# A change to a kernel

A Trainium2 kernel in Tile for eight cores. Each change is traced through the code before it is run; then its result is given, and at the end why.

## The inputs

From the reference program:

~~~python
D_MODEL = 1024
BATCH = 1
SEQ = 1024
DEPTH = 1
CTX_LEN = 256
GRID_W = 64
ATTN_HEADS = 4
ATTN_HEAD_DIM = 64
ATTN_V_DIM = 2 * ATTN_HEAD_DIM
ATTN_QK_W = ATTN_HEADS * 2 * ATTN_HEAD_DIM
ATTN_V_W = ATTN_HEADS * ATTN_V_DIM
CONV_W = 512
CONV_K = 3
MIX_W = ATTN_V_W + CONV_W
PROJ_W = 2 * ATTN_QK_W + ATTN_V_W + 3 * CONV_W
Q_BLOCK = 128
ROPE_BASE = 10000.0
ROT_AXIS = ATTN_HEAD_DIM // 2
N_EXPERTS = 16
CAP_FACTOR = 2
D_EXPERT = 1024
EPS = 1e-6
kernel_name = "hybrid_diffattn_shortconv_ecmoe_dit"
_drawn_inputs = setup_float32
def setup_float32(seed: int = 0) -> dict:
    key = jax.random.key(0)
    ks = jax.random.split(key, 24)
    f32 = jnp.float32
    nrm = lambda k, shape, s: jax.random.normal(k, shape, f32) * s
    gain = lambda k: 1.0 + 0.05 * jax.random.normal(k, (DEPTH, D_MODEL), f32)
    return {
        "x": nrm(ks[0], (BATCH, SEQ, D_MODEL), 1.0),
        "c": nrm(ks[1], (BATCH, D_MODEL), 1.0),
        "ctx": nrm(ks[2], (BATCH, CTX_LEN, D_MODEL), 1.0),
        "c_ctx": nrm(ks[3], (D_MODEL,), 1.0),
        "w_ada": nrm(ks[4], (DEPTH, D_MODEL, 6 * D_MODEL), 0.5 * D_MODEL ** -0.5),
        "b_ada": nrm(ks[5], (DEPTH, 6 * D_MODEL), 0.01),
        "norm_pre_mix": gain(ks[6]),
        "norm_post_mix": gain(ks[7]),
        "norm_pre_ffn": gain(ks[8]),
        "norm_post_ffn": gain(ks[9]),
        "w_in": nrm(ks[10], (DEPTH, D_MODEL, PROJ_W), D_MODEL ** -0.5),
        "conv_w": nrm(ks[11], (DEPTH, CONV_K, CONV_W), CONV_K ** -0.5),
        "lambda_q1": nrm(ks[12], (DEPTH, ATTN_HEAD_DIM), 0.1),
        "lambda_k1": nrm(ks[13], (DEPTH, ATTN_HEAD_DIM), 0.1),
        "lambda_q2": nrm(ks[14], (DEPTH, ATTN_HEAD_DIM), 0.1),
        "lambda_k2": nrm(ks[15], (DEPTH, ATTN_HEAD_DIM), 0.1),
        "subln_g": 1.0 + 0.05 * jax.random.normal(ks[16], (DEPTH, ATTN_V_DIM), f32),
        "w_out": nrm(ks[17], (DEPTH, MIX_W, D_MODEL), MIX_W ** -0.5),
        "w_router": nrm(ks[18], (DEPTH, D_MODEL, N_EXPERTS), D_MODEL ** -0.5),
        "w_gate": nrm(ks[19], (DEPTH, N_EXPERTS, D_MODEL, D_EXPERT), D_MODEL ** -0.5),
        "w_up": nrm(ks[20], (DEPTH, N_EXPERTS, D_MODEL, D_EXPERT), D_MODEL ** -0.5),
        "w_down": nrm(ks[21], (DEPTH, N_EXPERTS, D_EXPERT, D_MODEL), D_EXPERT ** -0.5),
    }
def setup_float32(seed=0):
    import zlib
    import numpy as np
    out = dict(_drawn_inputs(seed))
    spreads = {}
    factors = {'norm_post_ffn': 3.813,
     'lambda_q1': 2.726,
     'lambda_q2': 8.0,
     'lambda_k2': 3.059,
     'subln_g': 3.413}
    for name, (base, spread) in spreads.items():
        noise = np.random.default_rng([zlib.crc32(name.encode()), seed]).standard_normal(out[name].shape)
        drawn = base * np.exp(spread * noise) if base else spread * noise
        out[name] = __import__('jax').numpy.asarray(drawn.astype(out[name].dtype))
    for name, factor in factors.items():
        out[name] = (out[name] * factor).astype(out[name].dtype)
    return out
def setup_inputs():
    return {k: jnp.asarray(v).astype(jnp.bfloat16) for k, v in setup_float32(0).items()}
~~~

## The kernel

This version passes the check below. Parts that the changes do not touch are left out, as marked.

~~~python
import math
import numpy as np
from concourse.libnrt import PhysicalAddress
from concourse.replica_groups import get_dma_mask_from_physical, logical_to_physical_core_id
from concourse import mybir, bass
dt = mybir.dt
AX = mybir.AxisListType.X
ALU = mybir.AluOpType
AF = mybir.ActivationFunctionType
BF, FH, F32 = dt.bfloat16, dt.float16, dt.float32
M8 = ("core_a", "core_b", "hbm")
M4 = ("core_a", "core_b")
EPS = 1e-6
def input_shard_spec():
    return {
        "w_gate": (None, M8, None, None),
        "w_up": (None, M8, None, None),
        "w_down": (None, M8, None, None),
        "w_ada": (None, None, M8),
        "b_ada": (None, M8),
        "conv_w": (None, None, M4),
    }
def _consts():
    p = np.arange(128)
    ident = np.eye(128)
    R = np.zeros((128, 128))
    for m in range(128):
# ... lines 28 to 33 left out
    iota = np.tile(np.arange(128) - 1000.0, (128, 1))
# ... lines 35 to 38 left out
    c16 = np.concatenate([ident, R, tri, ones, iota, mask, np.tile(np.array([0.0, 1.0, 1.0, 0.0]), (128, 1))], 1).astype(np.float16)
    rows = 16
    row = np.repeat(np.arange(rows), 64).astype(np.float64)
    col = np.tile(np.arange(64), rows).astype(np.float64)
# ... lines 43 to 48 left out
    E = np.zeros((48, 16, 128))
# ... lines 50 to 53 left out
def kernel(tc, ins, outs):
    nc = tc.nc
    out = outs[0]
    G = [list(range(8))]
    V, S, P, T, D = nc.vector, nc.scalar, nc.gpsimd, nc.tensor, nc.sync
# ... lines 59 to 62 left out
    def after(late, early):
        tc.add_manual_dep(late.ins, early.ins.name, mybir.DependencyInfo(mybir.DependencyClass.Sync, mybir.DependencyReason.DATA),
                          reason="issue order")
# ... lines 66 to 68 left out
    with tc.sbuf_pool(name="sb", bufs=1) as sb, tc.sbuf_pool(name="wk", bufs=2) as wk, \
            tc.psum_pool(name="pa", bufs=2) as pa, tc.psum_pool(name="pb", bufs=2) as pb, \
            tc.psum_pool(name="pc", bufs=2) as pc:
        def A(name):
            return pa.tile([128, 1024], F32, name=name, tag="a")
        def B(name):
            return pb.tile([128, 512], F32, name=name, tag="b")
        def C(name):
            return pc.tile([128, 512], F32, name=name, tag="c")
        vec = sb.tile([32, 128], BF, name="vec")
        V.memset(vec[:], 0.0)
        s2t = sb.tile([128, 8192], BF, name="s2t", tag="s2")
        wada = s2t[:, 0:6144].rearrange("p (k n) -> p k n", k=8)
        xcT = s2t[:, 6144:8192].rearrange("p (k n) -> p k n", k=8)
        c16 = sb.tile([128, 648], FH, name="c16")
        S.preload_act_table_set("silu_and_others")
        S.dma_start(out=vec[0:8, :], in_=ins["c"][0, :].rearrange("(k p) -> k p", p=128))
        S.dma_start(out=vec[8:16, :], in_=ins["c_ctx"][:].rearrange("(k p) -> k p", p=128))
        S.dma_start(out=vec[16:22, :], in_=ins["b_ada"][0, :].rearrange("(k p) -> k p", p=128))
        S.dma_start(out=vec[22:30, :], in_=ins["norm_pre_mix"][0, :].rearrange("(k p) -> k p", p=128))
# ... lines 89 to 93 left out
        xown = sb.tile([128, 1024], BF, name="xown")
# ... lines 95 to 97 left out
        vecb = sb.tile([32, 128], BF, name="vecb")
        P.memset(vecb[:], 0.0)
        def load_vecb():
            D.dma_start(out=vecb[0:8, :], in_=ins["norm_pre_ffn"][0, :].rearrange("(k p) -> k p", p=128))
            D.dma_start(out=vecb[8:9, :], in_=ins["subln_g"][:, :])
            D.dma_start(out=vecb[9:17, :], in_=ins["norm_post_mix"][0, :].rearrange("(k p) -> k p", p=128))
            D.dma_start(out=vecb[17:25, :], in_=ins["norm_post_ffn"][0, :].rearrange("(k p) -> k p", p=128))
            D.dma_start(out=vecb[25:28, :], in_=ins["conv_w"][0, :, :])
        lam4 = sb.tile([128, 4, 64], BF, name="lam4")
        xn = sb.tile([128, 10, 1024], BF, name="xn", tag="s1")
        wraw = sb.tile([128, 8, 6, 128], BF, name="wraw", tag="s3")
        wi = ins["w_in"][0].rearrange("(k p) (s n) -> p k s n", p=128, n=512)
        def load_x(i):
            return D.dma_start(out=xn[:, i:i + 2], in_=ins["x"][0, i * 128:(i + 2) * 128, :].rearrange("(i p) d -> p i d", p=128))
        def load_w(s):
            return D.dma_start(out=wraw[:, :, s, :], in_=wi[:, :, s, bass.ds(h * 128, 128)])
# ... lines 114 to 118 left out
        cs = sb.tile([128, 2, 1088], FH, name="cs", tag="cmp")
# ... lines 120 to 130 left out
        e48 = sb.tile([48, 256], FH, name="e48")
        D.dma_start(out=e48[:], in_=e48_d[:, bass.ds(pid * 256, 256)])
        wr = sb.tile([128, 8, 16], BF, name="wr")
        D.dma_start(out=wr[:], in_=ins["w_router"][0].rearrange("(k p) e -> p k e", p=128))
        wo = sb.tile([128, 8, 1024], BF, name="wo", tag="s7")
# ... lines 136 to 139 left out
        def load_experts(group, gate=None):
            for nm, e, k0, k1 in group:
                if (nm, e) not in wts:
                    lst, tag = {"w_gate": (wg, (None, "s3")), "w_up": (wu, (None, "s4")), "w_down": (wd, ("s2", "s5"))}[nm]
                    wts[nm, e] = sb.tile([128, 8, 1024], BF, name=f"{nm}{e}", tag=tag[e] or f"{nm}{e}")
# ... lines 145 to 154 left out
        ones_t = sb.tile([128, 128], FH, name="ones_t")
        P.memset(ones_t[:], 1.0)
        ident, Rm, tri, ones, iota, mask = (c16[:, 0:128], c16[:, 128:256], c16[:, 256:384], ones_t[:],
                                            c16[:, 512:640], c16[:, 640:644])
        identb = sb.tile([128, 128], BF, name="identb")
        V.tensor_copy(identb[:], ident)
        epst = sb.tile([128, 1], F32, name="epst")
        V.memset(epst[:], EPS)
        onesb = sb.tile([128, 1], BF, name="onesb")
        P.memset(onesb[:], 1.0)
        def rms_rstd(dst, ms, w=1):
            m = sb.tile([128, w], F32, name=f"ms{nc_[0]}")
            nc_[0] += 1
            S.activation(m[:], ms, AF.Ln, bias=epst[:])
            return S.activation(dst, m[:], AF.Exp, scale=-0.5)
        nc_ = [0]
        def warm(n, rhs=None):
            pw = A("pw")
            for i in range(n):
                i_ = T.matmul(pw[:, 0:512], lhsT=identb[:], rhs=xn[:, 0, 0:512] if rhs is None else rhs, start=True, stop=True)
            return i_
        pv = B("pv")
        pvb = pv[:].bitcast(BF)[:, 0:16]
        T.transpose(pvb, vec[0:16, :], identb[0:16, 0:16])
        csil = sb.tile([128, 2, 8], FH, name="csil")
        i_silu = S.activation(csil[:].rearrange("p a b -> p (a b)"), pvb, AF.Silu)
        after(S.preload_act_table_set("natural_log_exp_and_others"), i_silu)
        pv2 = B("pv2")
        pv2b = pv2[:].bitcast(BF)[:, 0:32]
        T.transpose(pv2b, vec[:], identb[0:32, 0:32])
        cols = sb.tile([128, 64], F32, name="cols")
        V.tensor_copy(cols[:, 0:30], pv2b[:, 0:30])
        pm = B("pm")
        for k in range(8):
# ... lines 189 to 194 left out
        pay = sb.tile([128, 14], F32, name="pay")
        V.memset(pay[:, 13:14], 0.0)
        junk = sb.tile([128, 1024], BF, name="junk")
        S.activation(junk[:], xown[:], AF.Square, scale=1 / 32, accum_out=pay[:, 12:13])
        V.tensor_tensor(pay[:, 0:12].rearrange("p (j v) -> p j v", v=2), pm[:, 0:12].rearrange("p (j v) -> p j v", v=2),
                        cols[:, 16:22].unsqueeze(2).broadcast_to([128, 6, 2]), op=ALU.add)
        modr = sb.tile([128, 8, 14], F32, name="modr")
        with tc.collective(replica_groups=G, shared_outs=[modr[:]], sems=1) as cc:
            inc = cc.remote_dma_broadcast_einops(modr[:], pay[:], remote_sem=cc.sems[0], repeat="R p f -> S p R f")
            cc.wait_inc(cc.sems[0], inc, acquire=[modr[:]])
        xT = sb.tile([128, 8, 1092], BF, name="xT", tag="s4")
# ... lines 206 to 208 left out
        def xpose(i):
            pt = B(f"xt{i}") if i % 2 == 0 or i > 7 else C(f"xt{i}")
            xps[i] = pt[:].bitcast(BF).rearrange("p (k t) -> p k t", k=8)
            for k in range(8):
                T.transpose(xps[i][:, k, :], xn[:, i, k * 128:(k + 1) * 128], identb[:])
        def xevac(i):
            dst = xT[:, :, 1 + i * 128:1 + (i + 1) * 128] if i < 8 else xcT[:, :, (i - 8) * 128:(i - 7) * 128]
            if i % 2 == 0:
                V.tensor_copy(dst, xps[i])
            else:
                S.copy(dst, xps[i])
        s5t = sb.tile([128, 8192], FH, name="s5t", tag="s5")
        wp = s5t[:, 0:6144].rearrange("p (s k n) -> p s k n", k=8, s=6)
        wc = s5t[:, 6144:8192].rearrange("p (s k n) -> p s k n", k=8, s=2)
        wr2 = wraw[:].rearrange("p k s n -> p s k n")
        def scale_pool(dst, src, v, halves=2, k0=0):
            for a_ in range(halves):
                n_ = dst.shape[1] // halves
                ks = slice(a_ * n_, (a_ + 1) * n_)
                i_ = P.tensor_tensor(dst[:, ks], src[:, ks], s1[:, k0 + ks.start:k0 + ks.stop, v:v + 1].broadcast_to([128, n_, 128]), op=ALU.mult)
                if pscale:
                    after(i_, pscale[-1])
                pscale.append(i_)
# ... lines 232 to 245 left out
        bias = sb.tile([128, 12], F32, name="bias")
        def bias_cols(secs):
            pbias = B("pbias")
            for s in secs:
                for k in range(8):
                    T.matmul(pbias[:, 2 * s:2 * s + 2], lhsT=wr2[:, s, k], rhs=shv[:, k, :],
                             start=s == secs[0] and k == 0, stop=k == 7, skip_group_check=True)
            lo, hi = 2 * min(secs), 2 * max(secs) + 2
            def done():
                V.tensor_copy(bias[:, lo:hi], pbias[:, lo:hi])
            return done
        def view(t_, off, w):
            return t_[:, bass.ds(off, 1024)].rearrange("p (c t) -> p c t", t=128)[:, :, 0:w]
        P0 = par * 64
        mod = sb.tile([128, 8, 12], F32, name="mod")
        mv = mod[:].rearrange("p r (j v) -> p (r j) v", v=2)
        ss = sb.tile([128, 10], F32, name="ss")
        rstd = sb.tile([128, 10], F32, name="rstd")
        s1 = sb.tile([128, 8, 2], F32, name="s1v")
        shv = sb.tile([128, 8, 2], FH, name="shv")
        shb = sb.tile([128, 2, 128], FH, name="shb", tag="OT")
        drstd = sb.tile([128, 10, 128], FH, name="drstd", tag="ds2")
        rsb = sb.tile([128, 1348], FH, name="rsb", tag="hte0")
        kn = sb.tile([128, 3, 512], FH, name="kn", tag="csr")
        P.memset(rsb[:, 0:1], 0.0)
        P.memset(rsb[:, 1025:1092], 0.0)
        P.memset(cs[:, :, 1024:1088], 0.0)
        kT = [sb.tile([128, 1280], FH, name="kA", tag="kt"), sb.tile([128, 1280], FH, name="kB", tag="yb")]
        qT = [sb.tile([128, 512], FH, name="qA"), sb.tile([128, 512], FH, name="qB")]
        for m in range(2):
            P.memset(kT[m][64 - m * 64:128 - m * 64, :], -64.0)
        ab = sb.tile([128, 2, 1024], FH, name="ab", tag="t4y")
        abq = sb.tile([128, 2, 8, 64], FH, name="abq", tag="abq")
        def angles(hf):
            sl = slice(hf * 512, (hf + 1) * 512)
            V.tensor_tensor(kn[:, hf], pks[hf][:, 0:512], rsb[:, 1 + hf * 512:513 + hf * 512], op=ALU.mult)
            for a_ in range(2):
                V.scalar_tensor_tensor(ab[:, a_, sl], kn[:, hf], bias[:, 2:3], cs[:, a_, sl], op0=ALU.add, op1=ALU.mult)
        pks = []
        def proj_k(hf):
            pks.append(A("pk"))
            for k in range(8):
                T.matmul(pks[hf][:, 0:512], lhsT=wp[:, 1, k], rhs=xT[:, k, 1 + hf * 512:1 + (hf + 1) * 512],
                         start=k == 0, stop=k == 7)
        def rotate(dst, ab_):
            pr = C("pr")
            for n_, (l_, r_) in enumerate(((ident, ab_[0]), (Rm, ab_[1]))):
                T.matmul(pr[:], lhsT=l_, rhs=r_, start=n_ == 0, stop=n_ == 1)
            for m in range(2):
                i_ = S.copy(dst[m], pr[m * 64:m * 64 + 64, :])
            return i_
        ET = mybir.EngineType
        with tc.manual_schedule(engines={ET.PE, ET.Activation, ET.DVE}):
            xpose(0)
            xpose(1)
            xevac(0)
            xevac(1)
            V.tensor_copy(mod[:], modr[:, :, 0:12])
            rms_rstd(rstd[:, 0:8], modr[:, :, 12], 8)
            V.scalar_tensor_tensor(s1[:], mv[:, 8:16, :], 1.0, cols[:, 22:30].unsqueeze(2).broadcast_to([128, 8, 2]),
                                   op0=ALU.add, op1=ALU.mult)
            V.tensor_copy(shv[:], mv[:, 0:8, :])
            scale_w1(1)
            warm(3)
            xpose(2)
            xpose(3)
            warm(3)
            xevac(2)
            xevac(3)
            for i in range(8):
                V.tensor_scalar(drstd[:, i], ident, rstd[:, i:i + 1], None, op0=ALU.mult)
            xpose(4)
            px = A("px")
            for hf in range(2):
                T.matmul(px[:, hf * 512:(hf + 1) * 512], lhsT=ones,
                         rhs=drstd[:, hf * 4:(hf + 1) * 4].rearrange("p i t -> p (i t)"), start=True, stop=True)
            S.copy(rsb[:, 1:1025], px[:])
            xpose(5)
            xevac(4)
            xevac(5)
            xpose(6)
            xpose(7)
            xevac(6)
            xevac(7)
            bias_done = bias_cols((1,))
            proj_k(0)
            bias_done()
            scale_pool(wp[:, 0, 0:4], wr2[:, 0, 0:4], 0, 1)
            for k in range(4, 8):
                V.tensor_scalar(wp[:, 0, k], wr2[:, 0, k], s1[:, k, 0:1], None, op0=ALU.mult)
            angles(0)
            for i in range(2):
                S.activation(junk[:], xn[:, 8 + i], AF.Square, scale=1 / 32, accum_out=ss[:, 8 + i:9 + i])
            rms_rstd(rstd[:, 8:10], ss[:, 8:10], 2)
            bias_done = bias_cols((0,))
            pq = A("pq")
            pq3 = pq[:, 0:512].rearrange("p (c t) -> p c t", t=64)
            for k in range(8):
                T.matmul(pq3, lhsT=wp[:, 0, k], rhs=view(xT[:, k], P0 + 1, 64), start=k == 0, stop=k == 7)
            bias_done()
            rotate([kT[m][m * 64:m * 64 + 64, 0:512] for m in range(2)], (ab[:, 0, 0:512], ab[:, 1, 0:512]))
            qn = kn[:, 2].rearrange("p (c t) -> p c t", t=64)
            V.tensor_tensor(qn, pq3, view(rsb, P0 + 1, 64), op=ALU.mult)
            for a_ in range(2):
                V.scalar_tensor_tensor(abq[:, a_], qn, bias[:, 0:1], view(cs[:, a_], P0, 64), op0=ALU.add, op1=ALU.mult)
            proj_k(1)
            for k in range(5):
                S.activation(wc[:, 0, k], wr2[:, 1, k], AF.Copy, scale=s1[:, k, 1:2])
            bias_done2 = bias_cols((2,))
            bias_done2()
            for i in range(8, 10):
                V.tensor_scalar(drstd[:, i], ident, rstd[:, i:i + 1], None, op0=ALU.mult)
            rotate([qT[m][m * 64:m * 64 + 64, :] for m in range(2)], [abq[:, a_].rearrange("p c t -> p (c t)") for a_ in range(2)])
            angles(1)
            xpose(8)
            S.copy(xcT[:, :, 0:128], xps[8])
        scale_pool(wp[:, 2], wr2[:, 2], 0)
        scale_pool(wc[:, 0, 5:8], wr2[:, 1, 5:8], 1, 1, 5)
        after(P.tensor_tensor(shb[:], ident.unsqueeze(1).broadcast_to([128, 2, 128]), bias[:, 4:6].unsqueeze(2).broadcast_to([128, 2, 128]),
                              op=ALU.mult), pscale[-1])
        scale_pool(wc[:, 1], wr2[:, 2], 1)
        scale_pool(wp[:, 4], wr2[:, 4], 0)
        sh2 = sb.tile([128, 8], F32, name="sh2v")
        P.tensor_copy(sh2[:], mv[:, 24:32, 0])
        PT = sb.tile([128, 2, 5, 1024], FH, name="PT", tag="s1")
        mxp = [sb.tile([128, 128], BF, name=f"mxp{qh}") for qh in range(2)]
        mx3 = [sb.tile([128, 4, 3], F32, name=f"mx3{qh}") for qh in range(2)]
        for t_ in mxp:
            P.memset(t_[:], 0.0)
        def rowmax(qh, pi, ql):
            n0, n1 = ((0, 512), (512, 1024), (1024, 1280))[pi]
            qt = qh * 2 + ql
            ps = A("ps1")
            for m in range(2):
                r0 = m * 64
                i_ = T.matmul(ps[:, m * 512:m * 512 + n1 - n0], lhsT=qT[m][r0:r0 + 64, qt * 128:(qt + 1) * 128], rhs=kT[m][r0:r0 + 64, n0:n1],
                         start=True, stop=True)
            V.reduce_max(mx3[qh][:, ql:4:2, pi], ps[:].rearrange("p (m x) -> p m x", m=2)[:, :, 0:n1 - n0], axis=AX)
            return i_
        def maxcols(qh):
            for m in range(2):
                V.reduce_max(mxp[qh][:, 64 - m * 64 + 2 * qh:64 - m * 64 + 2 * qh + 2], mx3[qh][:, 2 * m:2 * m + 2, :], axis=AX)
        def maxrows(qh):
            pmt = B("pmt")
            pmtb = pmt[:].bitcast(BF)[:, 0:128]
            T.transpose(pmtb, mxp[qh][:], identb[:])
            for m in range(2):
                hs = slice(64 - m * 64, 128 - m * 64)
                V.tensor_tensor(qT[m][hs, qh * 256:(qh + 1) * 256].rearrange("p (a b) -> p a b", a=2),
                                pmtb[hs, :].unsqueeze(1).broadcast_to([64, 2, 128]),
                                mask[hs, 2 * qh:2 * qh + 2].unsqueeze(2).broadcast_to([64, 2, 128]), op=ALU.mult)
        pos_, o1s, so, ro = {}, {}, {}, {}
        def scores(qh, kp):
            st = A("st")
            for k2 in range(2):
                kt = kp * 2 + k2
                for m in range(2):
                    T.matmul(st[:, m * 512 + k2 * 256:m * 512 + (k2 + 1) * 256], lhsT=kT[m][:, kt * 128:(kt + 1) * 128],
                             rhs=qT[m][:, qh * 256:(qh + 1) * 256], start=True, stop=True)
            S.activation(PT[:, qh, kp], st[:], AF.Exp, scale=0.125)
        def values(qh, kp):
            if kp == 0:
                pos_[qh] = [C("po"), C("po")]
            for k2 in range(2):
                kt = kp * 2 + k2
                for ql in range(2):
                    for m in range(2):
                        off = m * 512 + k2 * 256 + ql * 128
                        T.matmul(pos_[qh][ql][:, m * 256:m * 256 + 129], lhsT=PT[:, qh, kp, off:off + 128], rhs=vv[:, vidx[kt], 0:129],
                                 start=kt == 0 and m == 0, stop=kt == 9, skip_group_check=True)
        def combine_maps(qh):
            so[qh] = sb.tile([128, 2], F32, name=f"so{qh}")
            ro[qh] = sb.tile([128, 2], F32, name=f"ro{qh}")
            o1s[qh] = []
            rcs = [sb.tile([128, 2], F32, name=f"rc{qh}{ql}") for ql in range(2)]
            o0s = []
            for ql in range(2):
                p_ = pos_[qh][ql]
                V.reciprocal(rcs[ql][:], p_[:].rearrange("p (m f) -> p m f", m=2)[:, :, 128])
                o0 = wk.tile([128, 128], F32, name="o0", tag="o0")
                o0s.append(o0)
                if qh == 1:
                    S.activation(o0[:], p_[:, 0:128], AF.Copy, scale=rcs[ql][:, 0:1])
                else:
                    V.tensor_scalar(o0[:], p_[:, 0:128], rcs[ql][:, 0:1], None, op0=ALU.mult)
            for ql in range(2):
                V.tensor_scalar(rcs[ql][:, 1:2], rcs[ql][:, 1:2], nlam[:], None, op0=ALU.mult)
            for ql in range(2):
                o1 = sb.tile([128, 128], F32, name=f"o1{qh}{ql}", tag=f"o1t{ql}")
                V.scalar_tensor_tensor(o1[:], pos_[qh][ql][:, 256:384], rcs[ql][:, 1:2], o0s[ql][:], op0=ALU.mult, op1=ALU.add)
                o1s[qh].append(o1)
        def subln_a(qh):
            for ql in range(2):
                S.activation(junk[:, 0:128], o1s[qh][ql][:], AF.Square, scale=128 ** -0.5, accum_out=so[qh][:, ql:ql + 1])
            rms_rstd(ro[qh][:], so[qh][:], 2)
        def subln_b(qh):
            ons = []
            for ql in range(2):
                on = wk.tile([128, 128], FH, name="on", tag="on")
                V.tensor_scalar(on[:], o1s[qh][ql][:], ro[qh][:, ql:ql + 1], None, op0=ALU.mult)
                ons.append(on)
            pot = B("pot")
            poth = pot[:].bitcast(FH)[:, 0:256]
            for ql in range(2):
                tail_pe.append(T.transpose(poth[:, ql * 128:(ql + 1) * 128], ons[ql][:], ident))
            V.tensor_scalar(snd[:, 0, 4 * qh:4 * qh + 4, :], poth.rearrange("p (c t) -> p c t", t=64), sg[:], None, op0=ALU.mult)
        tail_pe = []
        bvb = sb.tile([128, 2, 128], FH, name="bvb", tag="wk2")
        vsrc = sb.tile([128, 5, 130], FH, name="vsrc", tag="snd")
        snd = sb.tile([128, 2, 8, 64], FH, name="snd", tag="snd")
        rec = sb.tile([128, 2, 8, 64], FH, name="rec", tag="sl0")
        def send_half(a_):
            with tc.collective(replica_groups=G, shared_outs=[rec[:, a_]], sems=1) as cc:
                inc = cc.remote_dma_broadcast_einops(rec[:, a_], snd[:, a_], remote_sem=cc.sems[0], rearrange="R p S f -> S p R f")
                cc.wait_inc(cc.sems[0], inc, acquire=[rec[:, a_]])
        P.memset(vsrc[:, :, 128:130], 1.0)
        rown = sb.tile([128, 5], F32, name="rown")
        P.tensor_copy(rown[:, 0:4], rstd[:, bass.ds(par * 4, 4)])
        P.tensor_copy(rown[:, 4:5], rstd[:, bass.ds(par + 8, 1)])
        vall = sb.tile([128, 8, 650], FH, name="vall", tag="w_up0")
        vv = sb.tile([128, 10, 130], FH, name="vv", tag="sl1")
        vidx = [0, 1, 2, 3, 5, 6, 7, 8, 4, 9]
        def value_bias():
            pbv = C("pbv")
            T.matmul(pbv[:, 0:256], lhsT=ones, rhs=shb[:].rearrange("p a b -> p (a b)"), start=True, stop=True)
            S.copy(bvb[:].rearrange("p a b -> p (a b)"), pbv[:, 0:256])
        def value_rows(i):
            pvv = C("pvv")
            for k in range(8):
                if i < 4:
                    T.matmul(pvv[:, 0:128], lhsT=xT[:, k, bass.ds(par * 512 + 1 + i * 128, 128)], rhs=wp[:, 2, k], start=k == 0, stop=k == 7)
                else:
                    T.matmul(pvv[:, 0:128], lhsT=xcT[:, k, bass.ds(par * 128, 128)], rhs=wc[:, 1, k], start=k == 0, stop=k == 7)
            S.activation(vsrc[:, i, 0:128], pvv[:, 0:128], AF.Copy, scale=rown[:, i:i + 1])
            if i:
                i_add.append(add_bias(i))
        def add_bias(i):
            return P.tensor_tensor(vsrc[:, i, 0:128], vsrc[:, i, 0:128], bvb[:, 0 if i < 4 else 1], op=ALU.add)
        def value_exchange():
            with tc.collective(replica_groups=G, shared_outs=[vall[:]], sems=1) as cc:
                inc = cc.remote_dma_broadcast_einops(vall[:], vsrc[:].rearrange("p a b -> p (a b)"), remote_sem=cc.sems[0],
                                                     repeat="R p f -> S p R f")
                cc.wait_inc(cc.sems[0], inc, acquire=[vall[:]])
        gx = sb.tile([128, 4, 8, 66], FH, name="gx", tag="t4h")
        gcn, xcn, gbn, uu = gx[:, 0], gx[:, 1], gx[:, 2, :, 0:64], gx[:, 3]
        def conv_gx(s, dstt, hf):
            pg = B("pg")
            pg3 = pg[:, 0:264].rearrange("p (c t) -> p c t", t=66)
            dst = dstt[:, hf * 4:hf * 4 + 4]
            for k in range(8):
                T.matmul(pg3, lhsT=wp[:, s, k], rhs=view(xT[:, k], P0, 66)[:, hf * 4:hf * 4 + 4, :], start=k == 0, stop=k == 7)
            S.copy(dst, pg3)
            i_ = P.tensor_tensor(dst, dst, view(rsb, P0, 66)[:, hf * 4:hf * 4 + 4], op=ALU.mult)
            after(i_, i_pool[-1])
            i_pool.append(i_)
        def conv_gb(k0, k1):
            if k0 == 0:
                pgb_.append(B("pgb"))
            pgb3 = pgb_[0][:].rearrange("p (c t) -> p c t", t=64)
            for k in range(k0, k1):
                T.matmul(pgb3, lhsT=wp[:, 3, k], rhs=view(xT[:, k], P0 + 1, 64), start=k == 0, stop=k == 7, skip_group_check=True)
        pgb_ = []
        def conv_gbn():
            pgb3 = pgb_[0][:].rearrange("p (c t) -> p c t", t=64)
            V.tensor_tensor(gbn, pgb3, view(rsb, P0 + 1, 64), op=ALU.mult)
        yy = sb.tile([128, 2, 8, 64], F32, name="yy", tag="t4y")
        def conv_uu():
            V.tensor_scalar(xcn, xcn, bias[:, 10:11], None, op0=ALU.add)
            V.scalar_tensor_tensor(uu, gcn, bias[:, 8:9], xcn, op0=ALU.add, op1=ALU.mult)
            P.tensor_tensor(uu[:, 0, 0:1], uu[:, 0, 0:1], c16[:, bass.ds(644 + par * 2, 1)], op=ALU.mult)
            i_uu = P.tensor_tensor(uu[:, 7, 65:66], uu[:, 7, 65:66], c16[:, bass.ds(645 + par * 2, 1)], op=ALU.mult)
            i_pool.append(i_uu)
        def conv_taps():
            y0, y1 = yy[:, 0], yy[:, 1]
            V.tensor_scalar(y0, uu[:, :, 0:64], cols[:, 55:56], None, op0=ALU.mult)
            V.scalar_tensor_tensor(y1, uu[:, :, 1:65], cols[:, 56:57], y0, op0=ALU.mult, op1=ALU.add)
            V.scalar_tensor_tensor(y0, uu[:, :, 2:66], cols[:, 57:58], y1, op0=ALU.mult, op1=ALU.add)
        def conv_out():
            V.scalar_tensor_tensor(snd[:, 1], gbn, bias[:, 6:7], yy[:, 0], op0=ALU.add, op1=ALU.mult)
        gcol = sb.tile([128, 2, 8], F32, name="gcol")
        s2 = sb.tile([128, 8], F32, name="s2v")
        wrs = sb.tile([128, 8, 16], F32, name="wrs")
        wgs = sb.tile([128, 8, 16], F32, name="wgs", tag="wk1")
        pbe_ = sb.tile([128, 16], F32, name="pbe_")
        w3 = sb.tile([128, 2, 8, 3, 16], BF, name="w3", tag="hte1")
        be3 = sb.tile([128, 3, 16], BF, name="be3")
        W2all = sb.tile([128, 8, 48], BF, name="W2all")
        W2p = sb.tile([128, 48], BF, name="W2p")
        xw = sb.tile([128, 16], F32, name="xw")
        be = sb.tile([128, 16], F32, name="be")
        onesbb = sb.tile([128, 128], BF, name="onesbb")
        P.memset(onesbb[:], 1.0)
        def split3(E, dst, src, tag):
            r_ = sb.tile(list(src.shape), F32, name="r_", tag=tag)
            E.tensor_copy(dst[0], src)
            E.tensor_tensor(r_[:], src, dst[0], op=ALU.subtract)
            E.tensor_copy(dst[1], r_[:])
            return E.tensor_tensor(dst[2], r_[:], dst[1], op=ALU.subtract)
        def fold_t():
            pwt = B("pwt")
            pwtb = pwt[:].bitcast(BF).rearrange("p (k t) -> p k t", k=8)
            wsl = wo[:, bass.ds(pid, 1), :].rearrange("p a f -> p (a f)")
            for k in range(8):
                T.transpose(pwtb[:, k, :], wsl[:, k * 128:(k + 1) * 128], identb[:])
            V.tensor_copy(woT[:], pwtb)
        def fold_w():
            pw2 = B("pw2")
            for k in range(8):
                T.matmul(pw2[:, 0:48], lhsT=woT[:, k], rhs=w3[:, 0, k].rearrange("p s e -> p (s e)"), start=k == 0, stop=k == 7)
            w2 = sb.tile([128, 16], F32, name="w2")
            V.tensor_reduce(w2[:], pw2[:, 0:48].rearrange("p (s e) -> p e s", s=3), axis=AX, op=ALU.add)
            split3(V, [W2p[:, j * 16:(j + 1) * 16] for j in range(3)], w2[:], "w2r")
            with tc.collective(replica_groups=G, shared_outs=[W2all[:]], sems=1) as cc:
                inc = cc.remote_dma_broadcast_einops(W2all[:], W2p[:], remote_sem=cc.sems[0], repeat="R p f -> S p R f")
                cc.wait_inc(cc.sems[0], inc, acquire=[W2all[:]])
        def fold_x():
            pxw = B("pxw")
            for k in range(8):
                T.matmul(pxw[:, 0:48], lhsT=xT[:, k, bass.ds(pid * 128 + 1, 128)], rhs=w3[:, 1, k].rearrange("p s e -> p (s e)"),
                         start=k == 0, stop=k == 7)
            V.tensor_reduce(xw[:], pxw[:, 0:48].rearrange("p (s e) -> p e s", s=3), axis=AX, op=ALU.add)
        pieces = [slice(0, 512), slice(512, 768), slice(768, 1024)]
        pmx, pW_ = [], []
        def out_proj(hf, a_):
            sl = pieces[hf]
            if a_ == 1 and hf == 0:
                p0, p1 = A("pmx"), A("pmx")
                p2 = B("pW")
                pW_.append(p2)
                pmx.extend([p0[:, 0:512], p1[:, 0:256], p2[:, 256:512]])
            for hh in range(4):
                lhs = rec[:, a_, 2 * hh:2 * hh + 2, :].rearrange("p r t -> p (r t)")
                st, sp = a_ == 1 and hh == 0, a_ == 0 and hh == 3
                i_ = T.matmul(pmx[hf], lhsT=lhs, rhs=wo[:, a_ * 4 + hh, sl], start=st and hf < 2, stop=sp, skip_group_check=True)
                if hh == 0:
                    first = i_
                if hf == 0:
                    T.matmul(pW_[0][:, 0:48], lhsT=lhs, rhs=W2all[:, a_ * 4 + hh], start=st, stop=sp, skip_group_check=True)
            return first
        def fold_be():
            pbe = B("pbe")
            T.matmul(pbe[:, 0:48], lhsT=onesbb[:], rhs=be3[:].rearrange("p s e -> p (s e)"), start=True, stop=True)
            V.tensor_reduce(be[:], pbe[:, 0:48].rearrange("p (s e) -> p e s", s=3), axis=AX, op=ALU.add)
        def scale_act(s, k0, k1):
            for k in range(k0, k1):
                S.activation(wp[:, s, k], wr2[:, s, k], AF.Copy, scale=s1[:, k, 0:1])
        lam_init = 0.8 - 0.6 * math.exp(-0.3 * 0)
        dgs, i_gate, i_add, i_pool = [], [], [], []
        def make_dg(g):
            dg = sb.tile([128, 8, 128], FH, name="dg", tag=("ds1", "ds2")[g])
            dgs.append(dg)
            i_ = P.tensor_tensor(dg[:], ident.unsqueeze(1).broadcast_to([128, 8, 128]), gcol[:, g, :].unsqueeze(2).broadcast_to([128, 8, 128]),
                            op=ALU.mult)
            after(i_, i_pool[-1])
        with tc.manual_schedule(engines={ET.PE, ET.Activation, ET.DVE}):
            rowmax(0, 0, 0)
            rowmax(0, 0, 1)
            rotate([kT[m][m * 64:m * 64 + 64, 512:1024] for m in range(2)], (ab[:, 0, 512:1024], ab[:, 1, 512:1024]))
            xpose(9)
            pvb_ = C("pvb")
            pvbb = pvb_[:].bitcast(BF)[:, 0:32]
            T.transpose(pvbb, vecb[:], identb[0:32, 0:32])
            pxc = C("pxc")
            T.matmul(pxc[:, 0:256], lhsT=ones, rhs=drstd[:, 8:10].rearrange("p i t -> p (i t)"), start=True, stop=True)
            S.copy(cols[:, 30:58], pvbb[:, 0:28])
            xevac(9)
            S.copy(rsb[:, 1092:1348], pxc[:, 0:256])
            rowmax(0, 1, 0)
            value_rows(0)
            rowmax(0, 1, 1)
            V.scalar_tensor_tensor(s2[:], mv[:, 32:40, 0], 1.0, cols[:, 30:38], op0=ALU.add, op1=ALU.mult)
            pkc = C("pkc")
            for k in range(8):
                T.matmul(pkc[:, 0:256], lhsT=wc[:, 0, k], rhs=xcT[:, k, :], start=k == 0, stop=k == 7)
            kc_ = sb.tile([128, 256], FH, name="kc", tag="abq")
            V.tensor_tensor(kc_[:], pkc[:, 0:256], rsb[:, 1092:1348], op=ALU.mult)
            for m in range(2):
                hs = slice(m * 64, m * 64 + 64)
                S.activation(kT[m][hs, 1024:1280], kc_[hs, :], AF.Identity, bias=bias[hs, 3:4])
            value_bias()
            rowmax(1, 0, 0)
            add_bias(0)
            value_rows(1)
            rowmax(0, 2, 0)
            rowmax(0, 2, 1)
            value_rows(2)
            value_rows(3)
            maxcols(0)
            rowmax(1, 0, 1)
            value_rows(4)
            value_exchange()
            scale_act(5, 0, 8)
            maxrows(0)
            after(P.tensor_tensor(wrs[:], wr[:], s2[:].unsqueeze(2).broadcast_to([128, 8, 16]), op=ALU.mult), i_add[-1])
            split3(P, [w3[:, 1, :, j] for j in range(3)], wrs[:], "wk3")
            V.tensor_tensor(gcol[:, 0, :], mv[:, 16:24, 0], cols[:, 39:47], op=ALU.mult)
            V.tensor_tensor(gcol[:, 1, :], mv[:, 40:48, 0], cols[:, 47:55], op=ALU.mult)
            P.tensor_tensor(wgs[:], wrs[:], gcol[:, 0, :].unsqueeze(2).broadcast_to([128, 8, 16]), op=ALU.mult)
            i_pool.append(split3(P, [w3[:, 0, :, j] for j in range(3)], wgs[:], "wk3"))
            conv_gx(4, gcn, 0)
            i_gate.append(rowmax(1, 1, 0))
            conv_gx(4, gcn, 1)
            rowmax(1, 1, 1)
            conv_gx(5, xcn, 0)
            rowmax(1, 2, 0)
            rowmax(1, 2, 1)
            conv_gx(5, xcn, 1)
            wbe = sb.tile([128, 8, 16], F32, name="wbe", tag="wk2")
            after(P.tensor_tensor(wbe[:], wr[:], sh2[:].unsqueeze(2).broadcast_to([128, 8, 16]), op=ALU.mult), i_pool[-1])
            pscale.append(i_pool[-1])
            scale_pool(wp[:, 3], wr2[:, 3], 0)
            scores(0, 0)
            maxcols(1)
            S.copy(vv[:, 0:5].rearrange("p b f -> p (b f)"), vall[:, bass.ds(h * 2, 1)].rearrange("p a f -> p (a f)"))
            maxrows(1)
            scores(0, 1)
            V.tensor_copy(vv[:, 5:10].rearrange("p b f -> p (b f)"), vall[:, bass.ds(h * 2 + 1, 1)].rearrange("p a f -> p (a f)"))
            bias_cols((3, 4, 5))()
            lp = sb.tile([128, 2, 64], F32, name="lp", tag="abq")
            V.tensor_tensor(lp[:], lam4[:, 0::2, :], lam4[:, 1::2, :], op=ALU.mult)
            ls = sb.tile([128, 2], F32, name="ls")
            V.reduce_sum(ls[:], lp[:], axis=AX)
            woT = sb.tile([128, 8, 128], BF, name="woT", tag="csr")
            fold_t()
            values(0, 0)
            scores(0, 2)
            le = sb.tile([128, 2], F32, name="le")
            S.activation(le[:], ls[:], AF.Exp)
            conv_uu()
            values(0, 1)
            fold_w()
            scores(0, 3)
            nlam = sb.tile([128, 1], F32, name="nlam")
            V.scalar_tensor_tensor(nlam[:], le[:, 1:2], -lam_init, le[:, 0:1], op0=ALU.add, op1=ALU.subtract)
            sg = sb.tile([128, 1], F32, name="sg")
            V.tensor_scalar(sg[:], cols[:, 38:39], 1.0 - lam_init, None, op0=ALU.mult)
            values(0, 2)
            conv_taps()
            scores(0, 4)
            fold_x()
            make_dg(0)
            make_dg(1)
            values(0, 3)
            scores(1, 0)
            values(0, 4)
            scores(1, 1)
            combine_maps(0)
            subln_a(0)
            conv_gb(0, 4)
            scores(1, 2)
            conv_gb(4, 8)
            conv_gbn()
            conv_out()
            send_half(1)
            values(1, 0)
            scores(1, 3)
            values(1, 1)
            scores(1, 4)
            values(1, 2)
            subln_b(0)
            values(1, 3)
            values(1, 4)
            for hf in range(3):
                out_proj(hf, 1)
            combine_maps(1)
            subln_a(1)
            V.tensor_reduce(pbe_[:], wbe[:].rearrange("p k e -> p e k"), axis=AX, op=ALU.add)
            split3(V, [be3[:, j] for j in range(3)], pbe_[:], "ber")
            subln_b(1)
            fold_be()
        load_experts([("w_gate", 0, 0, 4)])
        load_experts([("w_gate", 0, 4, 8)], i_gate[0])
        load_experts([(nm, 0, 0, 8) for nm in ("w_down", "w_up")])
        send_half(0)
        G12 = sb.tile([128, 2, 1024], FH, name="G12")
        G1, G2 = G12[:, 0], G12[:, 1]
        def spread(g, late):
            dg = dgs[g]
            for hf in range(2):
                pgx = C("pgx")
                i_ = T.matmul(pgx[:], lhsT=ones, rhs=dg[:, hf * 4:(hf + 1) * 4].rearrange("p a b -> p (a b)"),
                              start=True, stop=True)
                after(i_, late)
                i_ = S.copy(G12[:, g, hf * 512:(hf + 1) * 512], pgx[:])
                if g == 1:
                    after(i_, i_ex)
        spread(0, tail_pe[-1])
        sm2 = sb.tile([128, 3], F32, name="sm2")
        gm = sb.tile([128, 1024], F32, name="gm", tag="t4y")
        hh_ = sb.tile([128, 1024], F32, name="hh", tag="t4h")
        hb = sb.tile([128, 1024], BF, name="hb", tag="kt")
        hall = sb.tile([128, 8, 1024], BF, name="hall", tag="s1")
        ssh2 = sb.tile([128, 3], F32, name="ssh2")
        junk2 = sb.tile([128, 256], F32, name="junk2", tag="csr")
        pay2 = sb.tile([128, 84], F32, name="pay2")
# ... lines 741 to 750 left out
        sm = sb.tile([128, 1], F32, name="sm")
        i_sm = V.reduce_sum(sm[:], sm2[:], axis=AX)
        rm = sb.tile([128, 1], F32, name="rm")
        rms_rstd(rm[:], sm[:])
        after(V.tensor_tensor(gm[:, 768:1024], pmx[2], G1[:, 768:1024], op=ALU.mult), i_sm)
        mixw = sb.tile([128, 16], F32, name="mixw")
# ... lines 757 to 772 left out
        lt = sb.tile([128, 16], F32, name="lt")
        V.scalar_tensor_tensor(lt[:], mixw[:], rm[:], xw[:], op0=ALU.mult, op1=ALU.add)
        sh_ = sb.tile([128, 1], F32, name="ssh")
        V.reduce_sum(sh_[:], ssh2[:], axis=AX)
        rms_rstd(pay2[:, 16:17], sh_[:])
        lg = sb.tile([128, 16], F32, name="lg")
        i_lg = V.scalar_tensor_tensor(lg[:], lt[:], pay2[:, 16:17], be[:], op0=ALU.mult, op1=ALU.add)
        nm = sb.tile([128, 1], F32, name="nm")
        V.tensor_reduce(nm[:], lg[:], axis=AX, op=ALU.max, negate=True)
        ex = sb.tile([128, 16], F32, name="ex")
        es = sb.tile([128, 1], F32, name="es")
# ... lines 784 to 786 left out
        b3 = sb.tile([128, 3, 16], BF, name="b3")
        r1 = sb.tile([128, 16], F32, name="r1")
# ... lines 789 to 794 left out
        def busy(n, gate=None):
            for _ in range(n):
                i_ = T.matmul(pwr[:, 0:512], lhsT=identb[:], rhs=xown[:, 0:512], start=True, stop=True)
                if gate is not None:
                    after(i_, gate)
# ... lines 800 to 807 left out
        affr = sb.tile([128, 8, 84], F32, name="affr", tag="snd")
# ... lines 809 to 817 left out
        a2 = sb.tile([128, 2, 8], F32, name="a2")
        V.tensor_copy(a2[:], affr[:, :, bass.ds(pid * 2, 2)].rearrange("p r e -> p e r"))
        na2 = sb.tile([128, 2, 8], F32, name="na2")
        V.tensor_scalar(na2[:], a2[:], -1.0, None, op0=ALU.mult)
        rs2 = sb.tile([128, 8], F32, name="rs2")
        V.tensor_copy(rs2[:], affr[:, :, 16])
        zz = sb.tile([128, 8], F32, name="zz")
        V.memset(zz[:], 1.0)
        mo = sb.tile([128, 2, 2048], BF, name="mo", tag="s7")
        OHr = mo[:, 0].rearrange("p (e i s) -> p e i s", i=8, e=2)
        OHg = mo[:, 1].rearrange("p (e i s) -> p e i s", i=8, e=2)
        xs0 = sb.tile([128, 2, 4, 128], BF, name="xs0", tag="abq")
        xs1 = sb.tile([128, 2, 4, 128], BF, name="xs1", tag="csr")
        xsT = lambda e, k: (xs0 if k < 4 else xs1)[:, e, k % 4]
        OT = sb.tile([128, 2, 1024], BF, name="OT", tag="OT")
        yb = sb.tile([128, 2, 1024], BF, name="yb", tag="yb")
        NB = 5
        OTall, yall = [], []
        poss = []
        def rank(e):
# ... lines 838 to 845 left out
            cnt = sb.tile([128, 8], F32, name=f"cnt{e}")
            nb = NB if e == 0 else 0
            if e == 0:
                arow = sb.tile([128, NB * 128], F32, name="arow", tag="ds2")
                S.copy(arow[:], par_[:, 0:NB * 128])
            for i in range(nb, 8):
                i_ = S.activation(junk[:], par_[:], AF.Sign, bias=na2[:, e, i:i + 1], accum_out=cnt[:, i:i + 1])
                if e == 1 and i > 2:
                    after(i_, i_xs[-1])
            sel = sb.tile([128, 8], FH, name=f"sel{e}")
            if e == 0:
                prk = B("prk")
                for i in range(8):
                    cmp_ = wk.tile([128, NB * 128], BF, name="cmp_", tag="cmp_")
# ... lines 860 to 866 left out
        def slots(e, nb, sel, cnt):
            V.tensor_scalar(sel[:, nb:8], cnt[:, nb:8], -768.0, None, op0=ALU.is_lt)
            inc_ = sb.tile([128, 9], FH, name=f"incp{e}")
# ... lines 870 to 874 left out
            pos = sb.tile([128, 8], F32, name=f"pos{e}")
# ... lines 876 to 879 left out
        def gather(e):
            pxs = [C("pxs"), C("pxs")]
            for i, k in [(i, k0 + k) for k0 in (0, 4) for i in range(8) for k in range(4)]:
                    i_ = T.matmul(pxs[k // 4][:, (k % 4) * 128:(k % 4 + 1) * 128], lhsT=hall[:, i, k * 128:(k + 1) * 128], rhs=OHr[:, e, i],
                             start=i == 0 and k % 4 == 0, stop=i == 7, skip_group_check=True)
            i_gx.append(i_)
            for k in range(4):
                i_v = V.tensor_scalar(xs0[:, e, k], pxs[0][:, k * 128:(k + 1) * 128], s2[:, k:k + 1], sh2[:, k:k + 1], op0=ALU.mult, op1=ALU.add)
                i_ = S.activation(xs1[:, e, k], pxs[1][:, k * 128:(k + 1) * 128], AF.Identity, scale=s2[:, 4 + k:5 + k], bias=sh2[:, 4 + k:5 + k])
            i_xs.append(i_)
            i_x0.append(i_v)
        i_x0 = []
        i_xs, i_gx, i_pp = [], [], []
        def weigh(e):
            for i in range(8):
                i_ = V.tensor_scalar(OHg[:, e, i], iota, poss[e][:, i:i + 1], a2[:, e, i:i + 1], op0=ALU.is_equal, op1=ALU.mult)
                if e == 0:
                    after(i_, i_x0[0])
        def share(e):
            po_ = B("poT")
            pob = po_[:].bitcast(BF)
            for i in range(8):
                T.transpose(pob[:, i * 128:(i + 1) * 128], OHg[:, e, i], identb[:])
            V.tensor_copy(OT[:, e], pob)
            o_ = sb.tile([128, 8, 1024], BF, name=f"OTall{e}", tag=("w_gate0", "s1")[e])
            OTall.append(o_)
            with tc.collective(replica_groups=G, shared_outs=[o_[:]], sems=1) as cc:
                inc = cc.remote_dma_broadcast_einops(o_[:], OT[:, e], remote_sem=cc.sems[0], repeat="R p f -> S p R f")
                cc.wait_inc(cc.sems[0], inc, acquire=[o_[:]])
        def ffn(e, mid=None):
            hTe = sb.tile([128, 8, 128], BF, name="hTe", tag=f"hte{e}")
            for fq in range(2):
# ... lines 912 to 922 left out
                sl_ = sb.tile([128, 512], F32, name="sl", tag=("sl0", "sl1")[fq])
# ... lines 924 to 938 left out
            y_ = sb.tile([128, 8, 128], BF, name=f"yall{e}", tag=("t4y", "snd")[e])
# ... lines 940 to 958 left out
        junk3 = sb.tile([128, 128], F32, name="junk3", tag="hte0")
        fs4 = sb.tile([128, 8, 65], F32, name="fs4", tag="kt")
        fs = fs4[:].bitcast(BF)
        for e in range(2):
            for p_, (lo, hi) in zip(pf, cuts):
# ... lines 964 to 969 left out
                if e == 1:
                    S.copy(fs[:, lo:hi, 0:128], p_[:, 0:(hi - lo) * 128].rearrange("p (a b) -> p a b", b=128))
                    for i in range(lo, hi):
                        if i in (4, 5, 6):
# ... lines 974 to 977 left out
        ff4 = sb.tile([128, 8, 65], F32, name="ff4", tag="ds1")
# ... lines 979 to 983 left out
        sf = sb.tile([128, 1], F32, name="sf")
        V.reduce_sum(sf[:], ff4[:, :, 64], axis=AX)
        rf = sb.tile([128, 1], F32, name="rf")
        rms_rstd(rf[:], sf[:])
        ht2 = sb.tile([128, 1024], F32, name="ht2", tag="t4y")
        ob = sb.tile([128, 1024], BF, name="ob", tag="ds2")
# ... lines 990 to 1001 left out
        oall = sb.tile([128, 7168], BF, name="oall", tag="s7")
# ... lines 1003 to 1025 left out
~~~

## The check

Each version is built for the chip and then run in the instruction-level simulator with its race detector on. The run must end, and the outputs must be finite and agree with the reference within bounds. A version can fail by a data race, a semaphore race, a deadlock, NaN or inf, wrong values, a read of memory that it has not written, or a refusal by the build. The simulator fills memory that was never written with NaN and refuses most reads of bytes that still belong to an earlier tile. Tile gives a tile its slot at its first write; tiles of one tag take their slots in the order in which the code first writes them, while other ready work may be reordered; a deadlock over slots is found when the kernel is built. The race detector takes semaphore waits and drains, with what follows from them, as order. Queue order serves between TensorE's matmuls and transposes, except in the row-tile case below; on another engine it does not order a compute instruction's write after an earlier compute instruction's read, whatever the distance. It also counts as data races, when nothing orders them, two engines on one PSUM bank and 32-partition quadrant, reads included; two matmuls from different row tiles of one tiling mode into one bank and quadrant; and two Pool instructions in which different Q7 cores both read or both write the same 16 partitions, the cores being counted from each operand's start partition. A wait on an engine's compute instruction covers its earlier compute instructions. Most reads of SBUF or PSUM bytes last written under another tensor's name are refused, padding included.

## Change 1, to the kernel above

~~~diff
--- before.py
+++ after.py
@@ -352,9 +352,6 @@
             for k in range(5):
                 S.activation(wc[:, 0, k], wr2[:, 1, k], AF.Copy, scale=s1[:, k, 1:2])
             bias_done2 = bias_cols((2,))
-            bias_done2()
-            for i in range(8, 10):
-                V.tensor_scalar(drstd[:, i], ident, rstd[:, i:i + 1], None, op0=ALU.mult)
             rotate([qT[m][m * 64:m * 64 + 64, :] for m in range(2)], [abq[:, a_].rearrange("p c t -> p (c t)") for a_ in range(2)])
             angles(1)
             xpose(8)
@@ -477,7 +474,7 @@
                 else:
                     T.matmul(pvv[:, 0:128], lhsT=xcT[:, k, bass.ds(par * 128, 128)], rhs=wc[:, 1, k], start=k == 0, stop=k == 7)
             S.activation(vsrc[:, i, 0:128], pvv[:, 0:128], AF.Copy, scale=rown[:, i:i + 1])
-            if i:
+            if i > 1:
                 i_add.append(add_bias(i))
         def add_bias(i):
             return P.tensor_tensor(vsrc[:, i, 0:128], vsrc[:, i, 0:128], bvb[:, 0 if i < 4 else 1], op=ALU.add)
@@ -600,19 +597,23 @@
         with tc.manual_schedule(engines={ET.PE, ET.Activation, ET.DVE}):
             rowmax(0, 0, 0)
             rowmax(0, 0, 1)
+            bias_done2()
+            for i in range(8, 10):
+                V.tensor_scalar(drstd[:, i], ident, rstd[:, i:i + 1], None, op0=ALU.mult)
             rotate([kT[m][m * 64:m * 64 + 64, 512:1024] for m in range(2)], (ab[:, 0, 512:1024], ab[:, 1, 512:1024]))
+            value_rows(0)
             xpose(9)
-            pvb_ = C("pvb")
+            pvb_ = B("pvb")
             pvbb = pvb_[:].bitcast(BF)[:, 0:32]
             T.transpose(pvbb, vecb[:], identb[0:32, 0:32])
+            S.copy(cols[:, 30:58], pvbb[:, 0:28])
+            xevac(9)
+            rowmax(0, 1, 0)
             pxc = C("pxc")
             T.matmul(pxc[:, 0:256], lhsT=ones, rhs=drstd[:, 8:10].rearrange("p i t -> p (i t)"), start=True, stop=True)
-            S.copy(cols[:, 30:58], pvbb[:, 0:28])
-            xevac(9)
             S.copy(rsb[:, 1092:1348], pxc[:, 0:256])
-            rowmax(0, 1, 0)
-            value_rows(0)
             rowmax(0, 1, 1)
+            value_rows(1)
             V.scalar_tensor_tensor(s2[:], mv[:, 32:40, 0], 1.0, cols[:, 30:38], op0=ALU.add, op1=ALU.mult)
             pkc = C("pkc")
             for k in range(8):
@@ -625,7 +626,7 @@
             value_bias()
             rowmax(1, 0, 0)
             add_bias(0)
-            value_rows(1)
+            add_bias(1)
             rowmax(0, 2, 0)
             rowmax(0, 2, 1)
             value_rows(2)
~~~

### Trace

1. The hunks in diff order.
   - First block: `bias_done2()` and the two `drstd[:, 8:10]` writes are removed. They touch `bias[:, 4:6]`, `pbias` (tag "b") and `drstd`.
   - `value_rows`: the guard becomes `if i > 1`, so `add_bias(1)` leaves the function and its entry leaves `i_add`.
   - Second block, start: `bias_done2()` and the `drstd` writes go in after two `rowmax` calls. `value_rows(0)` moves before `xpose(9)`, `pvb_` moves from tag "c" to "b", and the `cols` copy and `xevac(9)` move before the `pxc` matmul. `pxc` and the copy into `rsb[:, 1092:1348]` move after `rowmax(0, 1, 0)`, and `value_rows(1)` moves up.
   - Last hunk: an explicit `add_bias(1)` replaces the old call of `value_rows(1)`.

2. Where do readers of `bias[:, 4:6]` stand against the moved write?
   - `bias_cols((2,))` gives lo = 4 and hi = 6, and only `done()` runs `V.tensor_copy(bias[:, 4:6], pbias[:, 4:6])`.
   - Between the two manual blocks stands `P.tensor_tensor(shb[:], ident..., bias[:, 4:6].unsqueeze(2)...)`. It is traced after the first block and before the second.
   - Before the change, the copy came in the first block, so Pool had a read-after-write dependency on it. Now the read is traced first.

3. Could an earlier instruction have filled those columns?
   - The earlier calls are `bias_cols((1,))`, which writes columns 2:4, and `bias_cols((0,))`, which writes 0:2.
   - `bias_cols((3, 4, 5))` writes 6:12, later still.
   - `bias = sb.tile([128, 12], F32, name="bias")` has no memset in the printed lines, and its creation directly precedes `bias_cols`. The next lines up to the first block are printed and none of them writes columns 4:6.
   - The default tag is the name `bias`, with bufs=1, and no other printed tile carries that tag. Those bytes have no writer before the read.

4. Could the scheduler still put the Vector copy before the Pool read?
   - Dependencies are taken from the traced order. The Pool read comes first and the Vector write second, so the edge is write-after-read and the copy waits for the Pool multiply.
   - Pool is not in `engines={ET.PE, ET.Activation, ET.DVE}`, but reordering of ready work cannot cross that edge. `after(..., pscale[-1])` only places the multiply behind another Pool instruction.
   - The reversed order therefore holds on every schedule.

5. Does the edge form a cycle?
   - The Pool multiply needs `ident`, the slot of `shb` and earlier `scale_pool` work. That work needs `s1` and `wr2`, and none of it needs the second block.
   - The Vector copy waits, then proceeds. No deadlock arises here.

6. What reaches the data? `shb` is the identity times unwritten columns, so its 2 × 128 columns are garbage (NaN under the simulator's fill). `value_bias` multiplies `ones` by it into `bvb`, and each `add_bias` puts that into `vsrc`, which is broadcast to `vall`. The bad read itself comes first.

7. PSUM slots of tag "b" now run `pbias`, `xt8`, `xt9`, `pvb`. `xt9` takes a slot freed by `pbias` or `xt8`; the last reader of `pbias`, `bias_done2()`, is queued on Vector before `xpose(9)` is needed. `pvb` takes the other slot; `xt8` is read by the `S.copy` into `xcT[:, :, 0:128]` in the first block. The slots close.

8. Tag "c" runs `pr`, `pr`, `pvv`, `pxc`, `pvv`, `pkc`. Each has its ScalarE or VectorE reader queued ahead of the slot's next use; for instance `S.copy(rsb[:, 1092:1348], ...)` precedes the `kc_` multiply that reads it.

9. `drstd[:, 8:10]` is written before the `pxc` matmul reads it, and `rstd[:, 8:10]` comes from `rms_rstd` in the first block. This move is sound.

10. `add_bias(1)` comes after `value_bias` and after the activation into `vsrc[:, 1, 0:128]`. It is no longer in `i_add`, but the only printed use is `i_add[-1]`, which is still the entry of `value_rows(4)`. The shift of `value_rows(0)` and `value_rows(1)` needs only `rown`, `xT` and `wp[:, 2]`, all traced earlier.

11. The certain fault is the Pool multiply reading `bias[:, 4:6]` before any write of those bytes, as steps 2 to 4 show. The other moves hold. The forecast is a failure by a read of never-written memory, with NaN as its alternative face if the simulator reports the value and not the read.

Verdict before the run: it reads memory that it has not written, or goes out of bounds (chance of passing: 3 in 100).

### Result

The version read memory that it had not written, or went out of bounds.

~~~text
concourse.bass_interp.WorkerFailure: Worker process crashed during simulation: 1 (exit code 1), 2 (exit code 1), 3 (exit code 1), 4 (exit code 1), 5 (exit code 1), 6 (exit code 1), 7 (exit code 1), 8 (exit code 1)
Worker 1 raised RuntimeError: Attempt to read data for sbuf tensor bias_251 (id: 29) accessed memory that's uninitialized
(The other workers' errors are in this exception's `raised`, and on stderr.)
~~~

## Trying a fix

Steps 2 to 4 found it: the uninitialized `bias_251` is tile `bias`, whose columns 4:6 the Pool multiply into `shb` reads before the moved `bias_done2()` writes them. The multiply must be traced after that copy; moving it keeps the new Vector order.

~~~diff
--- before.py
+++ after.py
@@ -359,6 +359,4 @@
         scale_pool(wp[:, 2], wr2[:, 2], 0)
         scale_pool(wc[:, 0, 5:8], wr2[:, 1, 5:8], 1, 1, 5)
-        after(P.tensor_tensor(shb[:], ident.unsqueeze(1).broadcast_to([128, 2, 128]), bias[:, 4:6].unsqueeze(2).broadcast_to([128, 2, 128]),
-                              op=ALU.mult), pscale[-1])
         scale_pool(wc[:, 1], wr2[:, 2], 1)
         scale_pool(wp[:, 4], wr2[:, 4], 0)
@@ -599,4 +597,6 @@
             rowmax(0, 0, 1)
             bias_done2()
+            after(P.tensor_tensor(shb[:], ident.unsqueeze(1).broadcast_to([128, 2, 128]), bias[:, 4:6].unsqueeze(2).broadcast_to([128, 2, 128]),
+                                  op=ALU.mult), pscale[-1])
             for i in range(8, 10):
                 V.tensor_scalar(drstd[:, i], ident, rstd[:, i:i + 1], None, op0=ALU.mult)
~~~

The multiply becomes a read after the write of `bias[:, 4:6]`, and `value_bias` still follows it. Its `pscale[-1]` now names the last scaling of `wp[:, 4]`, which waits for nothing in the second block, so no cycle appears. `shb` remains the first tile of tag `OT`, and no space is added. The remaining risk is another fault in the moved value rows or PSUM slots that the crash hid; steps 7 to 10 find none. Chance of passing: 88 in 100.

The patched version passed the check.

The run confirms that tracing the multiply after `bias_done2()` cures the fault; the patched version was not run on a chip. Every line of the change stays. Given up is the multiply's early place on Pool: through `pscale[-1]` it now also waits for the scalings of `wc[:, 1]` and `wp[:, 4]`, whose data it does not need. No run tested whether naming an earlier scaling there would pass.

## Why change 1 failed

The rule comes from the tools' behaviour: Tile takes its dependencies from the traced order, and the simulator refuses most reads of unwritten bytes, this Pool multiply's among them. In the passing kernel the copy in the first block gave the Pool multiply a read-after-write wait. A chip would be harmed too (not run): the multiply would take leftover SBUF bytes, and `value_bias` and `add_bias` would carry them into `vsrc` and `vall`.

The trace in hindsight. The cause was reached. Steps 2 to 4 decided it: the column arithmetic 4:6, the lack of an earlier writer, and the reversed edge that makes the bad read certain.

Recounted: tag "b" runs `pbias`, `xt8`, `xt9`, `pvb`. On tag "c" `pr`, `pr`, `pvv`, `pxc`, `pvv`, `pkc` stands, with the second of these `pr` tiles in the second block. `i_add[-1]` is still the entry of `value_rows(4)`.

The patched version keeps `bias_done2()` at its late place, the moved `drstd` writes, the earlier `value_rows` calls and the explicit `add_bias(1)`. Its pass therefore bears out steps 7 to 10 for the simulator. Steps 2 and 4 rested on no left-out line. Step 3 also needs the body of `scale_w1`, which the first block calls and which is left out, to write none of these columns; the message bears that out.

To carry over. When a deferred write such as `bias_done2()` moves from one manually scheduled block to a later one, list the reads of any of those columns traced between its old and its new place, inside the blocks and between them, those on engines outside the manual schedule included, because Tile orders a read before a write that is traced after it.
